# A change to a kernel

A Trainium2 kernel in raw Bass. Each change is traced through the code before it is run; then its result is given, and at the end why.

## The inputs

From the reference program:

~~~python
D_MODEL = 1024
BATCH = 1
SEQ = 256
DEPTH = 2
N_META = 16
N_A_LAYERS = DEPTH // 2
N_B_LAYERS = DEPTH - N_A_LAYERS
CONV_W = 3
N_HEADS = 8
QK_NOPE_DIM = 128
QK_ROPE_DIM = 64
V_DIM = 128
Q_RANK = 384
KV_RANK = 256
ROPE_THETA = 10000.0
Q_BLOCK = 128
N_GROUPS = 8
EXPERTS_PER_GROUP = 8
N_EXPERTS = N_GROUPS * EXPERTS_PER_GROUP
TOP_K_IN_GROUP = 2
D_EXPERT = 256
EXPERT_BLOCK = 128
NORM_EPS = 1e-6
MIX_WIDTH = 2 * D_MODEL
HEAD_DIM = 128
HGRN_WIDTH = MIX_WIDTH // 2
NSA_WIDTH = MIX_WIDTH - HGRN_WIDTH
HGRN_HEADS = HGRN_WIDTH // HEAD_DIM
NSA_HEADS = NSA_WIDTH // HEAD_DIM
NSA_KV_GROUPS = 2
NSA_HEADS_PER_GROUP = NSA_HEADS // NSA_KV_GROUPS
KV_WIDTH = NSA_KV_GROUPS * HEAD_DIM
N_BRANCHES = 3
HGRN_CHUNK = 64
CMP_BLOCK = 32
CMP_STRIDE = 16
SEL_BLOCK = 64
N_SELECT = 16
WINDOW = 512
ROPE_THETA_2 = 500000.0
ROT_DIM = HEAD_DIM // 4
FORCE_SCORE = 1e4
IN_COLS = sum(IN_SPLITS)
_drawn_inputs = setup_inputs
def setup_inputs(seed=0):
    out = dict(first_inputs(seed))
    for name, value in second_inputs(seed + 1).items():
        if name != "x":
            out[name + "_2"] = value
    return out
def setup_inputs(seed=0):
    import zlib
    import numpy as np
    out = dict(_drawn_inputs(seed))
    spreads = {}
    factors = {'kv_norm_g': 6.676,
     'ckv_norm_g': 6.503,
     'cq_norm_g': 8.0,
     'cmp_pos_k_2': 8.0,
     'cmp_b1_k_2': 64.0,
     'cmp_b1_v_2': 8.0}
    for name, (base, spread) in spreads.items():
        noise = np.random.default_rng([zlib.crc32(name.encode()), seed]).standard_normal(out[name].shape)
        drawn = base * np.exp(spread * noise) if base else spread * noise
        out[name] = __import__('jax').numpy.asarray(drawn.astype(out[name].dtype))
    for name, factor in factors.items():
        out[name] = (out[name] * factor).astype(out[name].dtype)
    return out
~~~

## The kernel

This version passes the check below. Parts that the changes do not touch are left out, as marked.

~~~python
from contextlib import ExitStack
import concourse.bass as bass
from concourse import mybir
F32 = mybir.dt.float32
BF16 = mybir.dt.bfloat16
F32R = mybir.dt.float32r
I32 = mybir.dt.int32
U32 = mybir.dt.uint32
ALU = mybir.AluOpType
ACT = mybir.ActivationFunctionType
AX = mybir.AxisListType.X
P = 128
D = 1024
DC = D // P
META = 16
SEQ = 256
T = META + SEQ
TT = 3
TP = TT * P
HEADS = 8
EPS = 1e-6
UNIT = 2048
RING = 6
PAIRS_OF_SLOTS = RING // 2
G = 8
EG = 8
NE = G * EG
QUADS = NE // 4
SLOT = 32
# ... lines 30 to 35 left out
NCMP = 15
# ... lines 37 to 40 left out
CONV_UNITS = 16
MLA_UNITS = 12
L2_UNITS = 42
FIRST_2 = CONV_UNITS + MLA_UNITS
ARENA = 28272
F_F, F_Q, F_NQ, F_KS, F_KW, F_KC, F_VC, F_HZ, F_NZ = 0, 8, 16, 24, 26, 28, 30, 32, 40
SPLITS = dict(hq=1024, hf=1024, hi=1024, hz=1024, nq=1024, kc=256, vc=256, ks=256, vs=256, kw=256, vw=256, ng=24, nz=1024)
def units_2():
    at, first = 0, {}
# ... lines 50 to 61 left out
U_HF, U_HI, U_KC, U_VC, U_KS, U_KW, U_NQ, U_VS, U_VW, U_NZ, U_HZ = 0, 8, 12, 13, 14, 15, 16, 20, 21, 22, 26
FIRST = [("unit", u) for u in range(U_HI)]
JOBS = [[("unit", U_HI), ("unit", U_HI + 1)],
        [("unit", U_KC), ("unit", U_HI + 2)],
        [("unit", U_VC), ("unit", U_HI + 3)],
        [("unit", U_KS), ("unit", U_NQ), ("c1", 0)],
# ... lines 68 to 74 stand in the diff
BEFORE_HEADS = [("unit", U_NZ), ("unit", U_HZ)]
IN_HEADS = [("unit", u) for u in (U_NZ + 1, U_HZ + 1, U_NZ + 2, U_HZ + 2, U_HZ + 3, U_NZ + 3)]
GATED = {1: (0, 1), 3: (2, 3), 4: (4,), 5: (5,)}
HGRN_AT = {1: 0, 2: 1, 4: 2, 5: 3}
MAKES = FIRST + [m for job in JOBS for m in job] + BEFORE_HEADS + IN_HEADS
def tiles_2():
    at, out = 0, {}
    for what, n in MAKES:
# ... lines 83 to 87 left out
    at, out = 0, {}
    for what, n in MAKES:
# ... lines 90 to 92 left out
FETCHED, LAST_FETCHED = fetched_2()
SPLIT_2 = [m[0] == "unit" for m in MAKES if m[0] in ("unit", "c1")] + [True] * 8
PLAN = [(n % PAIRS_OF_SLOTS, split, 16 * (n // PAIRS_OF_SLOTS + 1))
# ... lines 96 to 107 left out
    at, out = 0, {}
# ... lines 109 to 112 left out
CONST_AT, CONST_N = offsets(CONST)
# ... lines 114 to 118 left out
    def next(self, sem, k=1):
        self.seen[sem.name] = self.seen.get(sem.name, 0) + k
        self.eng.wait_ge(sem, self.seen[sem.name])
class Chain(Turns):
# ... lines 123 to 125 left out
    def link(self, ins, sem=None):
        sem = sem or self.sem
        ins.then_inc(sem, 1)
        self.next(sem)
def build(nc, h_in, consts_in, vecs_in, dense, experts, out):
    with ExitStack() as ctx:
# ... lines 132 to 140 left out
        consts = sb("consts", [P, CONST_N])
        vecs, vecs_parts = sb_both("vecs", [P, VEC_N])
        hT = sb("hT", [P, DC, T])
# ... lines 144 to 150 left out
        small = {n: sb(f"{n}_bf16", [P, P], BF16) for n in ("ident", "ones", "upper", "mask")}
# ... lines 152 to 155 left out
        at_flat = sb("at", [P, UNIT])
        b_at = at_flat[:, :].rearrange("p (k t) -> p k t", k=PAIRS)
        psum = ctx.enter_context(nc.psum_tensor("banks", [P, 8, 512], F32))
        flat = psum[:, :, :].rearrange("p b n -> p (b n)")
        def C(name):
            a, n = CONST_AT[name]
            return consts[:, a:a + n]
# ... lines 163 to 197 left out
        b2 = {n: sem(f"b2_{n}") for n in (
            "lb_d lb_e pj_done pj_copied ng_done gate_ready sig_done lin_ready ln_done lv_d lv_e lv_kq lv_mm lv_at "
            "av_done o_copied osq osum olog oroot o_h rope_done kp_ready crope_done cs_ready ce_done c1_exp c1_ready z_ready "
            "sc_done mx_ready e_done p_ready pt_done pta_copied ptb_copied pv_done o_n "
            "wo_done wo_copied x_new n_new oh_hi oh_lo on_hi on_lo at_zero g_hi").split()}
# ... lines 203 to 222 left out
        mo_xs, mo_st, mo_stw, mo_sw = a(DC, P), a(TT, 4, SLOT), a(TT, 4, SLOT), a(TP)
        mo_silu, mo_h, mo_ht, mo_y = a(2 * P), a(2 * P), a(2, P), a(D)
        mo_rank, mo_w, mo_tmp = a(TT, NE), a(TT, NE), a(TT, NE)
        r8 = [a(TT, 8) for _ in range(10)]
        r1 = [a(TT) for _ in range(10)]
# ... lines 228 to 261 left out
        b_at_0 = a.at
# ... lines 263 to 268 stand in the diff
        c1_parts = [x[:, HEADS * SEQ:HEADS * SEQ + P] for x in (hT[:, :, :].rearrange("p c t -> p (c t)"), x2_flat)]
# ... lines 270 to 272 left out
        b_lb, b_lbi, b_lbt, b_bl, n_gate = a(2, 8), a(2, 8), a(2, 8), a(8), a(2, 24)
# ... lines 274 to 276 left out
        b_ns = [p_parts[:, F_F:F_F + DC, :], n_parts]
        b_ohs = [p_parts[:, F_Q:F_Q + HEADS, :], p_parts[:, F_HZ:F_HZ + HEADS, :]]
# ... lines 279 to 283 left out
        n_kc, n_vc, n_crt = a(2, NCMP), a(2, P), a(2, NCMP)
# ... lines 285 to 290 left out
        def wide(v):
            return v.rearrange("p a b -> p (a b)")
        block = ctx.enter_context(nc.Block())
        @block.sync
        def _(sp):
# ... lines 296 to 299 left out
            for n, x in enumerate(tokens_in):
                sp.dma_start(wide(hT[:, :, :])[:, n * half:n * half + half], h_in[:, n * half:n * half + half]).then_inc(x, 16)
            free = [None] * RING
            n_dense = 0
            def load_dense(*uses):
                nonlocal n_dense
                for use in uses:
                    slot = PLAN[n_dense][0]
                    if free[PAIRS_OF_SLOTS + slot]:
                        sp.wait_ge(*free[PAIRS_OF_SLOTS + slot])
                    sp.dma_start(ring[:, slot, :], dense[n_dense]).then_inc(landed[slot], 16)
# ... lines 311 to 313 left out
            def experts_first(layer, units):
                for u in units:
                    slot = u if u < RING else u - RING
                    use = (free if u < RING else free_more)[slot]
                    if use:
                        sp.wait_ge(*use)
# ... lines 320 to 326 stand in the diff
                        sp.wait_ge(route["lg_done"], layer + 1)
# ... lines 328 to 386 left out
        def _(pe):
            t = Turns(pe)
            n_unit, n_tile, n_split = 0, 0, 0
            def mm(o, lhsT, rhs, k, n):
                return pe.matmul(o, lhsT, rhs, start=(k == 0), stop=(k == n - 1))
            def mm3(o, lhsT, rhs, k, n):
                pe.matmul(o, lhsT[0], rhs[0], start=(k == 0), stop=False)
                pe.matmul(o, lhsT[0], rhs[1], start=False, stop=False)
                return pe.matmul(o, lhsT[1], rhs[0], start=False, stop=(k == n - 1))
            def whole_unit(a, b):
                nonlocal n_unit
                (slot, _, count), n_unit = PLAN[n_unit], n_unit + 1
                pe.wait_ge(landed[slot], count)
# ... lines 400 to 408 left out
            def both(views, *index):
                return [x[(slice(None), *index)] for x in views]
            every = slice(None)
            def norm_sum(sq, n, w, bank):
                for c in range(n):
# ... lines 414 to 422 stand in the diff
                    yield
            def logits(layer, k):
                if k == 0:
                    pe.wait_ge(moe_sem[layer]["sw_ready"], 1)
                    mm(psum[:, 0, 0:TT * 73], C("ident"), mo_sw[:, 0:TT * 73], 0, 2)
                wr = V(f"wr{layer}").rearrange("p (k n) -> p k n", k=8)
                t.next(route["x_gain"])
                for i in range(TT):
                    pe.matmul(psum[:, 0, i * 72:i * 72 + 72], mo_n[:, k, i * P:i * P + P], wr[:, k, :],
                              start=False, stop=False)
                t.next(nrm_sq)
                for i in range(TT):
                    n = min(P, T - i * P)
                    m = pe.matmul(psum[0:n, 0, TT * 72 + i:TT * 72 + i + 1], squares[:, k, i * P:i * P + n], C("ones")[:, 0:1],
                                  start=False, stop=False)
                if k == 7:
                    m = mm(psum[:, 0, 0:TT * 73], C("ident"), mo_sw[:, 0:TT * 73], 1, 2)
                return m
# ... lines 441 to 455 left out
            def residual(layer, src, begin):
# ... lines 457 to 466 left out
                for u in range(1, 4):
                    w = unit(8, 256, begun=True)
                    for half in range(2):
# ... lines 470 to 472 left out
                        for k in range(8):
                            rest(half, k)
# ... lines 475 to 486 stand in the diff
                        w = unit(8, 256, begun=True)
                        if j == part == 0:
# ... lines 489 to 506 left out
            def moe(layer):
# ... lines 508 to 515 left out
                for i in range(TT + 1):
                    n = min(i, TT - 1) + 1
# ... lines 518 to 530 stand in the diff
                    pe.wait_ge(s["sw_ready"], i + 1)
                    for c in range(DC):
# ... lines 533 to 537 left out
                half = pe.value_load(n_iter[0:1, 2 + layer:3 + layer], min_val=QUADS // 2, max_val=QUADS * ROUNDS // 2)
                def quad(i, odd):
# ... lines 540 to 547 stand in the diff
                                          start=(k == 0), stop=(k == 7), tile_position=(0, 32 * e))
# ... lines 549 to 569 left out
                    quad(pair * 2 + 1, True)
# ... lines 571 to 576 stand in the diff
                    next(ready)
                    for c in range(2):
                        m = mm3(psum[:, c, 0:T], both(w, k, slice(c * P, c * P + P)), both(ml_kvs, k, every), k, 8)
# ... lines 580 to 595 left out
                mm(psum[:, 6, 0:T], C("rotm"), ml_kr, 0, 1).then_inc(ml["krot_done"], 1)
                n_out = 0
                def tile(n=4):
                    nonlocal n_out
                    if n_out >= n:
                        pe.wait_ge(ml["pj_copied"], n_out - n + 1)
                    n_out += 1
                    return 7 if n == 1 else (n_out - 1) % 4
# ... lines 604 to 666 left out
                for h in range(HEADS):
# ... lines 668 to 681 left out
                    if h == HEADS - 2:
                        pe.wait_ge(ml["pj_copied"], n_out)
# ... lines 684 to 696 left out
            def layer2(layer):
                nonlocal n_tile
# ... lines 699 to 704 stand in the diff
                    if fresh[k]:
                        t.next(x_lo)
                        fresh[k] = False
                def bank(only=None):
                    nonlocal n_tile
                    n_tile += 1
                    if only is None:
                        if n_tile > 4:
                            pe.wait_ge(b2["pj_copied"], n_tile - 4)
                        return (n_tile - 1 - first_tile) % 4
                    free = n_tile - (1 if only == 7 else 2)
                    pe.wait_ge(b2["pj_copied"], free)
                    return only
                def tile(u, half, only=None):
                    nonlocal w
                    if half == 0:
                        w = unit(8, 256, begun=True)
                    o = psum[:, bank(only), 0:SEQ]
                    cut = slice(half * P, half * P + P)
                    for k in range(8):
                        rest(half, k)
                        normed_2(k)
                        if UNITS_2[u][0] == "v":
                            m = mm3(o, both(b_ns, k, cut), both(w, k, every), k, 8)
                        else:
                            m = mm3(o, both(w, k, cut), both(b_ns, k, every), k, 8)
                    m.then_inc(b2["pj_done"], 1)
# ... lines 732 to 742 left out
                def make(what, n):
                    if what == "unit":
                        if n == FIRST[0][1]:
                            both_tiles(n)
                            return
                        tile(n, 0)
                        tile(n, 1)
                        return
                    if what == "rot":
                        pe.wait_ge(b2["pj_copied"], first_tile + MADE["unit", n])
                        src = b_p[0:32, UNITS_2[n][1]:UNITS_2[n][1] + 2, :]
                        m = mm(psum[0:32, bank(), :], C("rotn")[0:32, :], wide(src), 0, 1)
                    if what == "c1":
                        b = bank()
                        kv, part = n // 2, n % 2
                        if part == 0:
                            t.next(b2["kp_ready"])
                        v = whole_unit(16, P)
                        for k in range(16):
                            e = k % 4
                            m = pe.matmul(psum[SLOT * e:SLOT * e + 2 * NCMP, b, 0:P], wide(n_kp[kv][:, 16 * part + k]), v[:, k, :],
                                          start=(k < 4), stop=(k >= 12), tile_position=(0, SLOT * e))
                    if what == "c1sum":
                        o = psum[:, bank(), 0:2 * NCMP]
                        pe.wait_ge(b2["pj_copied"], first_tile + MADE["c1", 2 * n + 1])
                        for part in range(2):
                            m = mm(o, c1_parts[part], C("stack"), part, 2)
                    if what == "c2":
                        o = psum[:, bank(), :]
                        t.next(b2["c1_ready"])
                        if n == 0:
                            m = mm(o[:, 0:2 * NCMP], V(f"w2k{layer}"), wide(n_c1[0]), 0, 1)
                        else:
                            for g in range(2):
                                m = mm(o[0:NCMP, g * P:g * P + P], n_c1[1][:, g, :], V(f"w2v{layer}"), 0, 1)
                    if what == "crot":
                        o = psum[0:32, bank(), 0:2 * NCMP]
                        pe.wait_ge(b2["pj_copied"], first_tile + MADE["c2", 0])
                        m = mm(o, C("rotn")[0:32, :], wide(n_kc[0:32]), 0, 1)
                    m.then_inc(b2["pj_done"], 1)
                for m in FIRST[:4]:
# ... lines 784 to 794 stand in the diff
                    for m in JOBS[job]:
                        make(*m)
                    for part in range(2):
# ... lines 798 to 803 stand in the diff
                        for h in heads:
                            if job == 7:
                                m = mm(flat[:, 2048 + h * P:2048 + h * P + P], b_ke[:, h, 0:P], b_qe[:, h, P:SEQ], 0, 1)
# ... lines 807 to 811 left out
                def scores(h):
                    if h >= 2:
                        pe.wait_ge(b2["e_done"], HEADS * layer + h - 1)
                    for br, keys in ((0, F_KS), (1, F_KW)):
                        k = b_p[:, keys + h // 4, :]
                        for i, at, n in ((0, 0, P), (1, P, SEQ)):
                            b = 2 * (h % 2) + br
                            mm(psum[:, b, at:at + n], b_p[:, F_NQ + h, i * P:i * P + P], k[:, 0:n], 0, 2)
                            m = pe.matmul(psum[:, b, at + n - P:at + n], small["ident"][:, :], small["mask"][:, :], start=False, stop=True)
                    m.then_inc(b2["sc_done"], 1)
# ... lines 822 to 833 stand in the diff
                    v = [b_v[:, h // 2, i, (h % 2) * P:(h % 2) * P + P] for i in range(2)]
# ... lines 835 to 845 left out
                pe.wait_ge(b2["pj_copied"], n_tile)
# ... lines 847 to 905 left out
                        pe.wait_ge(b2["pj_copied"], n_tile)
# ... lines 907 to 938 left out
        def _(act):
# ... lines 940 to 949 left out
            def copy(o, i):
                return act.activation(o, i, ACT.Copy)
            to_split = [n for n, (_, split, _) in enumerate(PLAN) if split]
            def upper(last):
                while to_split and to_split[0] <= last:
                    slot, _, count = PLAN[to_split.pop(0)]
                    act.wait_ge(landed[slot], count)
                    copy(ring_parts[:, PAIRS_OF_SLOTS + slot, :], ring[:, slot, :]).then_inc(w_hi, 1)
# ... lines 958 to 987 left out
            def moe(layer):
# ... lines 989 to 999 left out
                for n in range(2):
                    act.wait_ge(route["dg_ready"], 2 * layer + n + 1)
                    act.activation(wide(r8[2 + 4 * n]), wide(r8[1 + 4 * n]), ACT.Exp).then_inc(route["exp_done"], 1)
                act.wait_ge(route["xr_done"], layer + 1)
                for i in range(TT):
# ... lines 1005 to 1012 stand in the diff
                with act.Fori(0, n) as i:
# ... lines 1014 to 1017 left out
                    copy(mo_sw[:, :], psum[:, 2, 0:TP]).then_inc(s["sw_ready"], 1)
                    act.wait_ge(s["used"], i * QU + 10)
                    copy(mo_y[:, 0:512], psum[:, 4, :]).then_inc(s["ya_ready"], 1)
# ... lines 1021 to 1028 left out
            def mla():
# ... lines 1030 to 1088 left out
                for h in range(HEADS):
                    t.next(ml["pt_done"])
                    pt, b = ml_pt[h % 2], 4 + h % 2
                    copy(pt[:, 0:2 * T - P], psum[:, b, 0:2 * T - P]).then_inc(ml["pt_copied"], 1)
                    n = T - 2 * P
                    copy(pt[0:n, 2 * T - P:2 * T - P + n], psum[0:n, b, 2 * T - P:2 * T - P + n]).then_inc(ml["pt_copied"], 1)
# ... lines 1095 to 1098 left out
                    if h == HEADS - 1:
                        upper(u + 10)
                    t.next(ml["pv_done"])
# ... lines 1102 to 1111 stand in the diff
                    n_tile += 1
                    if what == "unit":
                        kind, to = UNITS_2[n]
                        o = b_v[:, to, half, :] if kind == "v" else (b_ke if n < U_HF + 4 else b_p)[:, to + half, :]
                        m = copy(o, psum[:, b, 0:SEQ])
                    if what == "rot":
                        if n != U_KS:
                            t.next(b2["rope_done"])
                        m = copy(wide(n_rt[0:32]), psum[0:32, b, :])
                    if what == "c1":
                        for e in range(4):
                            rows = slice(SLOT * e, SLOT * e + 2 * NCMP)
                            m = copy(c1_parts[n % 2][rows, :], psum[rows, b, 0:P])
                    if what == "c1sum":
                        act.activation(wide(n_c1[n]), psum[:, b, 0:2 * NCMP], ACT.Identity, bias=V(f"b1{'kv'[n]}{layer}"))\
                           .then_inc(b2["pj_copied"], 1)
                        act.wait_ge(b2["pj_copied"], n_tile)
                        if n:
                            act.wait_ge(b2["c1_ready"], 2 * layer + 1)
                        act.activation(wide(n_ce), wide(n_c1[n]), ACT.Exp, scale=-1.0).then_inc(b2["c1_exp"], 1)
                        continue
                    if what == "c2":
                        if n == 0:
                            m = copy(wide(n_kc), psum[:, b, 0:2 * NCMP])
                        else:
                            m = copy(wide(n_vc[0:NCMP]), psum[0:NCMP, b, 0:2 * P])
                    if what == "crot":
                        m = copy(wide(n_crt[0:32]), psum[0:32, b, 0:2 * NCMP])
                    m.then_inc(b2["pj_copied"], 1)
            def layer2(layer):
# ... lines 1142 to 1146 left out
                for c in range(DC):
                    t.next(b2["n_new"])
                    copy(b_ns[0][:, c, :], b_n[:, c, :]).then_inc(x_hi, 1)
# ... lines 1150 to 1167 stand in the diff
                    land(*m, layer)
                half_d = [b_d[:, part * D:part * D + D] for part in range(2)]
                for job in range(9):
                    if job < 8:
                        for x in half_d:
                            t.next(b2["lv_d"])
                            act.activation(x, x, ACT.Exp).then_inc(b2["lv_e"], 1)
# ... lines 1175 to 1177 left out
                def gate(units):
                    for _, u in units:
                        act.wait_ge(b2["pj_copied"], LAYER_TILES * layer + MADE["unit", u])
# ... lines 1181 to 1193 left out
                act.activation(wide(n_cs), wide(n_cs), ACT.Exp).then_inc(b2["ce_done"], 1)
# ... lines 1195 to 1197 left out
                copy(wide(b_ke), flat[:, 2048:4096]).then_inc(b2["o_copied"], 1)
# ... lines 1199 to 1201 left out
                act.activation(wide(b_qe), flat[:, 2048:4096], ACT.Ln, scale=1.0 / P, bias=eps[:, :]).then_inc(b2["olog"], 1)
                t.next(b2["olog"])
                act.activation(wide(b_qe), wide(b_qe), ACT.Exp, scale=-0.5).then_inc(b2["oroot"], 1)
                exps(1)
# ... lines 1206 to 1215 stand in the diff
                        land(*IN_HEADS[h], layer, halves=(1,), only=7)
                    if h == 0:
                        gate(BEFORE_HEADS)
                    if h >= len(IN_HEADS):
# ... lines 1220 to 1241 stand in the diff
            moe(1)
            t.next(nrm_sum)
            act.activation(root[:, 0:SEQ], psum[:, 2, 0:SEQ], ACT.Sqrt, scale=1.0 / D, bias=eps_2[:, :]).then_inc(nrm_root, 1)
# ... lines 1245 to 1247 left out
        def _(gp):
# ... lines 1249 to 1251 left out
            def split_unit(n):
                slot = PLAN[n][0]
                gp.wait_ge(w_hi, n + 1)
                for at in (slice(0, UNIT // 2), slice(UNIT // 2, UNIT)):
# ... lines 1256 to 1262 stand in the diff
                gp.tensor_copy(hi, gates).then_inc(b2["g_hi"], 1)
                t.next(b2["g_hi"])
                lower(V(f"wng{layer}", vecs_parts), gates, hi).then_inc(b2["g_hi"], 1)
                t.next(b2["g_hi"])
                if layer:
                    gp.wait_ge(b2["av_done"], layer)
                gp.memset(wide(b_at), 0.0).then_inc(b2["at_zero"], 1)
                for h in range(HEADS):
# ... lines 1271 to 1276 left out
                    lower(b_ons[1][:, h, :], b_p[:, F_NZ + h, :], b_ons[0][:, h, :]).then_inc(b2["on_lo"], 1)
# ... lines 1278 to 1294 left out
        def _(v):
# ... lines 1296 to 1298 left out
            def lower_units(last):
                nonlocal n_split
                while n_split < len(to_split) and to_split[n_split] <= last:
                    if to_split[n_split] in BY_POOL:
                        n_split += 1
                        v.wait_ge(w_ready, 2 * n_split)
                        continue
                    slot, n_split = PLAN[to_split[n_split]][0], n_split + 1
                    v.wait_ge(w_hi, n_split)
                    for at in (slice(0, UNIT // 2), slice(UNIT // 2, UNIT)):
                        v.tensor_tensor(ring_parts[:, slot, at], ring[:, slot, at], ring_parts[:, PAIRS_OF_SLOTS + slot, at],
                                        ALU.subtract).then_inc(w_ready, 1)
# ... lines 1311 to 1323 left out
            def tt(o, a, b, op, sem=None):
                t.link(v.tensor_tensor(o, a, b, op), sem)
            def ts(o, a, s1, op1, s2=None, op2=None, sem=None):
                t.link(v.tensor_scalar(o, a, s1, s2, op1, op2) if op2 else v.tensor_scalar(o, a, s1, None, op1), sem)
            def stt(o, a, s, b, op1, op2, sem=None):
                t.link(v.scalar_tensor_tensor(o, a, s, b, op1, op2), sem)
            def red(o, a, op, sem=None):
                t.link(v.tensor_reduce(o, a, AX, op), sem)
            def rep(a, n):
                return a.unsqueeze(len(a.shape)).to_broadcast([*a.shape, n])
            def rep_mid(a, n):
                return a.unsqueeze(1).to_broadcast([a.shape[0], n, a.shape[1]])
            def residual(layer):
                s = moe_sem[layer]
                gain = V(f"ffn{layer}")
                for c in range(DC):
# ... lines 1340 to 1346 left out
                    if c == 2:
                        v.memset(mo_y[:, 0:512], 0.0).then_inc(s["ya_ready"], 1)
# ... lines 1349 to 1356 stand in the diff
                t.link(v.memset(cv_z[:, 0:2], 0.0))
# ... lines 1358 to 1364 left out
                for j in range(4):
                    lower_units(3 * j + 3)
                    for half in range(2):
# ... lines 1368 to 1371 left out
                        ts(cv_t, cv_z[:, 0:T], cw[:, 0, c:c + 1], ALU.mult)
# ... lines 1373 to 1379 stand in the diff
                if layer == 0:
# ... lines 1381 to 1391 left out
                gmax, gsum, pg = r1[0], r1[1], r1[2]
# ... lines 1393 to 1396 left out
                part = flat_tmp.rearrange("p (t g e) -> p t g e", t=TT, g=G)
# ... lines 1398 to 1401 left out
                prob, one, two = r8[6], r8[7], r8[8]
# ... lines 1403 to 1410 left out
                def over_groups(o, src, sem=None):
                    tt(o.rearrange("p t (g e) -> p t g e", g=G), rep(grp, 8),
                       src.unsqueeze(2).to_broadcast([P, TT, G, 8]), ALU.mult, sem)
# ... lines 1414 to 1425 stand in the diff
                def slots(quad4, base):
                    which = rep(mo_rank[:, :, bass.ds(quad4, 4)], SLOT)
# ... lines 1428 to 1430 left out
                def add(i, c):
                    v.wait_ge(s["cmb_done"], i * DC + c + 1)
                    v.tensor_tensor(hT[:, c, :], hT[:, c, :], psum[:, 6 + c % 2, 0:T], ALU.add).then_inc(s["add_done"], 1)
# ... lines 1434 to 1439 left out
                t.link(v.tensor_copy(n_iter[:, 2 + layer:3 + layer], r_c))
# ... lines 1441 to 1446 stand in the diff
                    ts(g_both[:, :], g_both[:, :], EPS, ALU.add)
                    t.link(v.tensor_copy(g_squares, rep(g_both[:, :], P)), both_gains)
# ... lines 1449 to 1451 left out
                with v.Fori(0, n) as i:
                    v.wait_ge(s["st_ready"], i + 1)
# ... lines 1454 to 1460 stand in the diff
                    v.tensor_tensor(mo_h, mo_silu, psum[:, 3, 256:512], ALU.mult).then_inc(s["h_ready"], 1)
                    v.wait_ge(s["ht_done"], i + 1)
                    v.tensor_copy(wide(mo_ht), psum[:, 3, 0:256]).then_inc(s["ht_ready"], 1)
# ... lines 1464 to 1473 left out
            def rope(x, rot, cos, sin, tmp, sem=None):
                tt(tmp, rot, sin, ALU.mult)
                tt(x, x, cos, ALU.mult)
                tt(x, x, tmp, ALU.add, sem)
            def mla():
# ... lines 1479 to 1519 left out
                for h in range(HEADS):
                    if h + 1 < HEADS:
                        probs(h + 1)
                    if h + 2 < HEADS:
# ... lines 1524 to 1530 stand in the diff
                tt(b_bl, lg[:, 0], lg[:, 1], ALU.max)
                tt(b_lbt, lg, rep_mid(b_bl, 2), ALU.subtract, b2["lb_d"])
# ... lines 1533 to 1541 left out
            def both_norms():
# ... lines 1543 to 1545 left out
                for c in range(DC + 1):
                    if c < DC:
                        v.scalar_tensor_tensor(b_n[:, c, :], h[:, c, :], g_both[:, c:c + 1], root[:, 0:SEQ], ALU.mult, ALU.mult)\
                         .then_inc(b2["n_new"], 1)
                    if c:
# ... lines 1551 to 1556 stand in the diff
                    m = v.scalar_tensor_tensor(x2[:, c, :], h[:, c, :], V("fing")[:, c:c + 1], root_x, ALU.mult, ALU.mult)
                m.then_inc(b2["x_new"], DC)
# ... lines 1559 to 1561 left out
            def layer2(layer):
                made = LAYER_TILES * layer
                def landed_by(what, n):
                    v.wait_ge(b2["pj_copied"], made + MADE[what, n])
                at = FIRST_2 + L2_UNITS * layer
                if layer:
# ... lines 1568 to 1574 stand in the diff
                tt(b_g, b_g, rep(b_lbi[:, layer], SEQ), ALU.mult)
                lower_units(at + 6)
# ... lines 1577 to 1729 left out
                for h in range(HEADS):
# ... lines 1731 to 1738 left out
                    v.tensor_copy(pt[0:NCMP, 1, 3 * P:4 * P], psum[0:NCMP, 5, 3 * P:4 * P]).then_inc(b2["ptb_copied"], 1)
# ... lines 1740 to 1744 left out
                    if h + 2 < HEADS:
# ... lines 1746 to 1752 stand in the diff
                t.link(v.reciprocal(root[:, 0:SEQ], root[:, 0:SEQ]))
                gain = V(f"post{layer}")
                for c in range(DC + 1):
# ... lines 1756 to 1758 left out
                    if c:
# ... lines 1760 to 1765 stand in the diff
            mla()
# ... lines 1767 to 1790 left out
    def rotation(half, heads=1):
# ... lines 1792 to 1797 left out
    def tables(theta, dim, at, heads=1):
# ... lines 1799 to 1809 left out
def laid_out(x):
# ... lines 1811 to 1846 left out
        for what, n in MAKES:
# ... lines 1848 to 1856 left out
    both = np.stack([gate, up], axis=5).transpose(0, 1, 3, 4, 2, 5, 6).reshape(2, QUADS, 8, P, UNIT)
# ... lines 1858 to 1872 left out
~~~

## The check

Each version is built for the chip and then run in the instruction-level simulator with its race detector on. The run must end, and the outputs must be finite and agree with the reference within bounds. A version can fail by a data race, a semaphore race, a deadlock, NaN or inf, wrong values, a read of memory that it has not written, or a refusal by the build. The simulator fills memory that was never written with NaN and refuses most reads of bytes that still belong to an earlier tile.

## Change 1, to the kernel above

~~~diff
--- before.py
+++ after.py
@@ -68,7 +68,7 @@
         [("unit", U_NQ + 1), ("c1", 1), ("rot", U_KS), ("rot", U_NQ)],
         [("unit", U_NQ + 2), ("c1sum", 0), ("c1", 2), ("rot", U_NQ + 1)],
         [("unit", U_NQ + 3), ("unit", U_KW), ("c1", 3), ("rot", U_NQ + 2)],
-        [("c1sum", 1), ("rot", U_NQ + 3), ("unit", U_VS), ("rot", U_KW)],
+        [("unit", U_VS), ("c1sum", 1), ("rot", U_NQ + 3), ("rot", U_KW)],
         [("c2", 0), ("c2", 1), ("unit", U_VW), ("crot", 0)]]
 POSITIONS = {2: 0, 3: 1}
 SPLIT_AT = {0: (1, 1), 1: (1, 1), 2: (1, 1), 3: (1, 1), 4: (0, 1), 5: (0, 1), 6: (1, 1), 7: (0, 1)}
@@ -263,6 +263,7 @@
         b_n, b_p, b_v = a(DC, SEQ), a(48, SEQ), a(6, 2, SEQ)
         over = a.at
         b_g, b_k, b_b, b_ke, b_qe = (a(HEADS, SEQ) for _ in range(5))
+        gate_rows = b_qe[0:24, 0, :]
         n_rt = a(2, SEQ)
         n_c1, n_ce = [a(2, NCMP), a(2, NCMP)], a(2, NCMP)
         b_d = hT[:, :, :].rearrange("p c t -> p (c t)")[:, 0:HEADS * SEQ]
@@ -320,7 +321,7 @@
                     sp.dma_start(expert_slot(u), experts[layer, 0, u]).then_inc(moe_sem[layer][f"landed{u}"], 16)
             def load_experts(layer):
                 m = moe_sem[layer]
-                experts_first(layer, range(RING))
+                experts_first(layer, [u for slot in (1, 2, 0) for u in (slot, PAIRS_OF_SLOTS + slot)])
                 sp.wait_ge(pr_done, 8 * layer + 8)
                 for u in range(TWICE, QU):
                     if u == 10:
@@ -414,9 +415,9 @@
                     t.next(nrm_sq)
                     m = mm(psum[:, bank, 0:w], C("ones"), sq[:, c, :], c, n)
                 m.then_inc(nrm_sum, 1)
-            def keep_clock(bank, n):
+            def keep_clock(bank, n, wide_=512):
                 for _ in range(n):
-                    mm(psum[:, bank, :], C("ones"), consts[:, 0:512], 0, 1)
+                    mm(psum[:, bank, 0:wide_], C("ones"), consts[:, 0:wide_], 0, 1)
             def split(n):
                 for _ in range(n):
                     t.next(x_lo)
@@ -475,12 +476,13 @@
                             m = mm3(psum[:, RESIDUAL[layer][c % 4], 0:T], both(w, k, slice(half * P, half * P + P)),
                                     both(src, k, every), k, 8)
                         m.then_inc(pr_done, 1)
-                        logits(layer, c - 2)
-                logits(layer, DC - 2)
+                        for k in (0, 1) if c == 2 else (c - 1,):
+                            logits(layer, k)
                 logits(layer, DC - 1).then_inc(route["lg_done"], 1)
             def conv():
                 t.next(const_in, 32)
                 norm_sum(squares, DC, T, 7)
+                keep_clock(6, 12, 256)
                 ready = split(DC)
                 for j in range(4):
                     for part in range(3):
@@ -518,13 +520,15 @@
                     for j in range(n):
                         m = mm(psum[:, 7, i * NE:i * NE + NE], small["upper" if j == i else "ones"][:, :], chosen[:, j, :], j, n)
                 m.then_inc(route["rank_done"], 1)
+                keep_clock(0, 1)
                 pe.wait_ge(route["xr_ready"], layer + 1)
                 def prep(n):
                     pe.wait_ge(s["st_ready"], n)
                     for c in range(DC):
                         for i in range(TT):
                             m = mm(flat[:, c * P:c * P + P], mo_row[:, i, c * P:c * P + P], wide(mo_st[:, i]), i, TT)
-                    m.then_inc(s["prep_done"], 1)
+                        if c % 4 == 3:
+                            m.then_inc(s["prep_done"], 1)
                 def combine(i):
                     pe.wait_ge(s["ya_ready"], i + 1)
                     pe.wait_ge(s["yd_ready"], i + 1)
@@ -540,8 +544,9 @@
                     def weights(u):
                         pe.wait_ge(s[f"landed{u}"], i * 16 + 16)
                         return expert_slot(u, odd).rearrange("p (e n) -> p e n", e=4)
-                    pe.wait_ge(s["xs_ready"], i + 1)
                     for k in range(8):
+                        if k % 4 == 0:
+                            pe.wait_ge(s["xs_ready"], i * 2 + (k // 4 + 1))
                         w = weights(k)
                         for e in range(4):
                             m = pe.matmul(psum[32 * e:32 * e + 32, 3, :], mo_xs[:, k, 32 * e:32 * e + 32], w[:, e, :],
@@ -571,6 +576,7 @@
                 combine(half * 2)
             def mla():
                 norm_sum(squares, DC, T, 5)
+                keep_clock(6, 4)
                 ready = split(DC)
                 w = unit(8, 256)
                 for k in range(8):
@@ -699,6 +705,7 @@
                 first_tile = n_tile
                 if layer:
                     norm_sum(b_qe, DC, SEQ, 7)
+                    keep_clock(6, 4)
                 fresh = [True] * DC
                 w = None
                 def normed_2(k):
@@ -784,11 +791,16 @@
                     make(*m)
                 wng = [x.rearrange("p (k n) -> p k n", k=8) for x in (wng_hi[:, :], V(f"wng{layer}", vecs_parts))]
                 pe.wait_ge(b2["g_hi"], 2 * layer + 2)
+                for k in range(8):
+                    m = mm3(psum[0:24, 4, 0:SEQ], both(wng, k, every), both(b_ns, k, every), k, 8)
+                m.then_inc(b2["ng_done"], 1)
+                for m in FIRST[4:6]:
+                    make(*m)
+                t.next(b2["gate_ready"])
                 for i in range(2):
-                    for k in range(8):
-                        m = mm3(psum[:, 4, i * 24:i * 24 + 24], both(b_ns, k, slice(i * P, i * P + P)), both(wng, k, every), k, 8)
+                    m = pe.transpose(psum[:, 5, i * 24:i * 24 + 24], gate_rows[:, i * P:i * P + P], C("ident")[0:24, 0:24])
                 m.then_inc(b2["ng_done"], 1)
-                for m in FIRST[4:]:
+                for m in FIRST[6:]:
                     make(*m)
                 t.next(b2["gate_ready"])
                 for job in range(9):
@@ -798,6 +810,9 @@
                         heads = range(4 * part, 4 * part + 4)
                         if job:
                             pe.wait_ge(b2["lv_at"], 18 * layer + 2 * job - (part == 0 and job < 8))
+                        if job == 7 and part == 0:
+                            pe.wait_ge(b2["pj_copied"], n_tile - 3)
+                            keep_clock((n_tile - first_tile) % 4, 1)
                         if job < 8:
                             t.next(b2["lv_kq"])
                         keys, queries = (b_ke, b_qe) if job < 8 else (b_k, b_p[:, F_Q:F_Q + HEADS])
@@ -822,12 +837,14 @@
                 t.next(b2["rope_done"], 6)
                 t.next(b2["crope_done"])
                 pe.wait_ge(b2["pj_copied"], n_tile)
-                for i in range(2):
+                def compressed_scores(i):
                     for h in range(HEADS):
-                        m = mm(psum[:, i, 3 * P + h * NCMP:3 * P + (h + 1) * NCMP], b_p[:, F_NQ + h, i * P:i * P + P],
-                               n_kc[:, h // 4, :], 0, 1)
+                        mm(psum[:, i, 3 * P + h * NCMP:3 * P + (h + 1) * NCMP], b_p[:, F_NQ + h, i * P:i * P + P],
+                           n_kc[:, h // 4, :], 0, 1)
+                compressed_scores(0)
+                tile(BEFORE_HEADS[0][1], 0, 2)
+                compressed_scores(1)
                 scores(0)
-                tile(BEFORE_HEADS[0][1], 0, 2)
                 tile(BEFORE_HEADS[0][1], 1, 3)
                 t.next(b2["lv_at"], 18)
                 for h in range(HEADS):
@@ -1005,8 +1022,9 @@
                     m = act.activation(mo_row[:, i, :], flat[:, 512 + i * D:512 + i * D + D], ACT.Copy, scale=r_t[:, i:i + 1])
                 m.then_inc(route["xr_ready"], 1)
                 def tokens(n):
-                    act.wait_ge(s["prep_done"], n)
-                    copy(wide(mo_xs), flat[:, 0:D]).then_inc(s["xs_ready"], 1)
+                    for half in range(2):
+                        act.wait_ge(s["prep_done"], n * 2 + (half - 1))
+                        copy(wide(mo_xs[:, 4 * half:4 * half + 4, :]), flat[:, half * 512:half * 512 + 512]).then_inc(s["xs_ready"], 1)
                 tokens(1)
                 act.wait_ge(route["iter_ready"], layer + 1)
                 n = act.value_load(n_iter[0:1, layer:layer + 1], min_val=QUADS, max_val=QUADS * ROUNDS)
@@ -1102,10 +1120,12 @@
                     copy(ml_os[0][:, h, :], psum[:, 6, 0:T])
                     copy(ml_o[:, h, :], psum[:, 6, 0:T]).then_inc(ml["o_ready"], 1)
             n_tile = 0
-            def land(what, n, layer, halves=(0, 1), only=None):
+            def upper_ahead(what, n, layer):
+                upper(FIRST_2 + L2_UNITS * layer + FETCHED[what, n] + 2)
+            def land(what, n, layer, halves=(0, 1), only=None, ahead=True):
                 nonlocal n_tile
-                if what in ("unit", "c1") and 0 in halves:
-                    upper(FIRST_2 + L2_UNITS * layer + FETCHED[what, n] + 2)
+                if what in ("unit", "c1") and 0 in halves and ahead:
+                    upper_ahead(what, n, layer)
                 for half in halves if what == "unit" else (0,):
                     b = (n_tile - LAYER_TILES * layer) % 4 if only is None else only
                     t.next(b2["pj_done"])
@@ -1150,18 +1170,21 @@
                 if layer == 0:
                     t.next(nrm_sum)
                     act.activation(root_x, psum[:, 5, 0:SEQ], ACT.Sqrt, scale=1.0 / D, bias=eps[:, :]).then_inc(nrm_root, 1)
-                    t.next(b2["lb_d"])
-                    act.activation(wide(b_lbt), wide(b_lbt), ACT.Exp).then_inc(b2["lb_e"], 1)
                 for m in FIRST[:4]:
+                    if layer == 0 and m == FIRST[2]:
+                        t.next(b2["lb_d"])
+                        act.activation(wide(b_lbt), wide(b_lbt), ACT.Exp).then_inc(b2["lb_e"], 1)
                     land(*m, layer)
                 f = wide(b_ke)
                 act.wait_ge(b2["pj_copied"], LAYER_TILES * layer + 8)
                 act.activation(wide(b_g), f, ACT.Sigmoid)
                 act.activation(wide(b_k), f, ACT.Sigmoid, scale=-1.0).then_inc(b2["sig_done"], 1)
                 t.next(b2["ng_done"])
-                act.activation(wide(n_gate), psum[:, 4, 0:48], ACT.Sigmoid).then_inc(b2["gate_ready"], 1)
+                act.activation(gate_rows, psum[0:24, 4, 0:SEQ], ACT.Sigmoid).then_inc(b2["gate_ready"], 1)
                 for m in FIRST[4:6]:
                     land(*m, layer)
+                t.next(b2["ng_done"])
+                copy(wide(n_gate), psum[:, 5, 0:48]).then_inc(b2["gate_ready"], 1)
                 t.next(b2["lin_ready"])
                 act.activation(wide(b_g), wide(b_g), ACT.Ln).then_inc(b2["ln_done"], 1)
                 for m in FIRST[6:]:
@@ -1206,10 +1229,16 @@
                 for h in range(HEADS):
                     pt = n_pt[h % 2]
                     if h < len(IN_HEADS):
-                        land(*IN_HEADS[h], layer, halves=(0,), only=7)
+                        land(*IN_HEADS[h], layer, halves=(0,), only=7, ahead=False)
                     t.next(b2["pt_done"])
                     copy(pt[:, 0, 0:3 * P], psum[:, 4, 0:3 * P]).then_inc(b2["pta_copied"], 1)
                     copy(pt[0:NCMP, 0, 3 * P:4 * P], psum[0:NCMP, 4, 3 * P:4 * P]).then_inc(b2["pta_copied"], 1)
+                    if h in HGRN_AT:
+                        t.next(b2["o_h"])
+                        at = HGRN_AT[h]
+                        copy(b_ohs[0][:, 2 * at:2 * at + 2, :], b_p[:, F_HZ + 2 * at:F_HZ + 2 * at + 2, :]).then_inc(b2["oh_hi"], 1)
+                    if h < len(IN_HEADS):
+                        upper_ahead(*IN_HEADS[h], layer)
                     if h + 2 < HEADS:
                         exps(h + 2)
                     if h < len(IN_HEADS):
@@ -1220,22 +1249,20 @@
                         upper(FIRST_2 + L2_UNITS * layer + LAST_FETCHED + h - len(IN_HEADS) + 2)
                     if h in GATED:
                         gate([IN_HEADS[n] for n in GATED[h]])
-                    if h in HGRN_AT:
-                        t.next(b2["o_h"])
-                        at = HGRN_AT[h]
-                        copy(b_ohs[0][:, 2 * at:2 * at + 2, :], b_p[:, F_HZ + 2 * at:F_HZ + 2 * at + 2, :]).then_inc(b2["oh_hi"], 1)
                     t.next(b2["o_n"])
                     copy(b_ons[0][:, h, :], b_p[:, F_NZ + h, :]).then_inc(b2["on_hi"], 1)
                 upper(FIRST_2 + L2_UNITS * layer + LAST_FETCHED + 4)
                 upper(FIRST_2 + L2_UNITS * layer + LAST_FETCHED + 5)
                 for c in range(DC):
-                    upper(FIRST_2 + L2_UNITS * layer + LAST_FETCHED + 6 + c // 2)
+                    upper(FIRST_2 + L2_UNITS * layer + LAST_FETCHED + 6 + min(c // 2, 2))
                     if c == DC - 2:
                         root_table()
                     act.wait_ge(b2["wo_done"], 16 * layer + DC + c + 1)
                     square(b_qe[:, c, :], psum[:, c, 0:SEQ])
                     copy(b_p[:, c, :], psum[:, c, 0:SEQ]).then_inc(b2["wo_copied"], 1)
                 norm_root(D, SEQ, 0, loaded=True)
+                if layer == 0:
+                    upper(FIRST_2 + L2_UNITS * layer + LAST_FETCHED + 9)
             conv()
             moe(0)
             mla()
@@ -1256,7 +1283,7 @@
                     lower(ring_parts[:, slot, at], ring[:, slot, at], ring_parts[:, PAIRS_OF_SLOTS + slot, at]).then_inc(w_ready, 1)
             def layer2(layer):
                 if layer:
-                    gp.wait_ge(b2["ng_done"], layer)
+                    gp.wait_ge(b2["ng_done"], 2 * layer)
                 else:
                     t.next(b2["n_new"], DC)
                 gates, hi = V(f"wng{layer}"), wng_hi[:, :]
@@ -1349,8 +1376,8 @@
                         v.memset(mo_y[:, 512:1024], 0.0).then_inc(s["yd_ready"], 1)
                     tt(hT[:, c, :], hT[:, c, :], psum[:, RESIDUAL[layer][c % 4], 0:T], ALU.add, pr_add)
                     v.tensor_scalar(mo_n[:, c, 0:T], hT[:, c, :], gain[:, c:c + 1], None, ALU.mult).then_inc(route["x_gain"], 1)
-                    if c == 3:
-                        lower_units((CONV_UNITS, FIRST_2)[layer] - 1)
+                    if c in (1, 3):
+                        lower_units((CONV_UNITS, FIRST_2)[layer] - 2 + c // 2)
             def conv():
                 v.memset(eps_2[:, :], EPS * EPS)
                 t.link(v.memset(eps[:, :], EPS), eps_set)
@@ -1373,7 +1400,7 @@
                         for k in range(1, 3):
                             stt(cv_t, cv_z[:, k:T + k], cw[:, k, c:c + 1], cv_t, ALU.mult, ALU.add)
                         tt(cv_yt[:, c, :], cv_t, psum[:, (6 * j + half) % 8, 0:T], ALU.mult, cv_y)
-                    lower_units(min(3 * j + 5, CONV_UNITS - 2))
+                    lower_units(min(3 * j + 5, CONV_UNITS - 3))
                 residual(0)
             def moe(layer):
                 s = moe_sem[layer]
@@ -1414,12 +1441,6 @@
                 over_groups(chosen[:, :, :], r8[0], route["route_ready"])
                 red(gsum, r8[2], ALU.add)
                 ts(r1[7], r1[6], 1.0, ALU.add)
-                tt(r1[7], r1[7], gsum, ALU.mult)
-                t.link(v.reciprocal(pg, r1[7]))
-                tt(two, two, rep(r1[6], 8), ALU.mult)
-                tt(one, one, two, ALU.add)
-                tt(one, one, rep(pg, 8), ALU.mult)
-                over_groups(mo_w, one)
                 v.wait_ge(route["rank_done"], layer + 1)
                 rank = psum[:, 7, 0:TT * NE].rearrange("p (t n) -> p t n", t=TT)
                 stt(mo_rank, rank, 1.0, chosen[:, :, :], ALU.add, ALU.mult, s["add_done"])
@@ -1441,6 +1462,12 @@
                 ts(r_c, r_c, -2.0, ALU.add)
                 t.link(v.tensor_copy(n_last[:, layer:layer + 1], r_c))
                 t.link(v.tensor_copy(n_iter[:, layer:layer + 1], r_n), route["iter_ready"])
+                tt(r1[7], r1[7], gsum, ALU.mult)
+                t.link(v.reciprocal(pg, r1[7]))
+                tt(two, two, rep(r1[6], 8), ALU.mult)
+                tt(one, one, two, ALU.add)
+                tt(one, one, rep(pg, 8), ALU.mult)
+                over_groups(mo_w, one)
                 if layer:
                     v.wait_ge(route["xr_done"], layer + 1)
                     tt(g_both[:, :], V("fing"), V("fing"), ALU.mult)
@@ -1454,7 +1481,7 @@
                     v.wait_ge(s["stw_done"], i + 1)
                     v.tensor_tensor(mo_stw, mo_st, rep(mo_w[:, :, bass.ds((i % QUADS) * 4, 4)], SLOT), ALU.mult)\
                      .then_inc(s["stw_ready"], 1)
-                    v.wait_ge(s["prep_done"], i + 1)
+                    v.wait_ge(s["prep_done"], i * 2 + 2)
                     v.wait_ge(s["stw_ready"], i + 1)
                     slots(((i + 1) % QUADS) * 4, ((i + 1) // QUADS) * SLOT)
                     v.wait_ge(s["silu_done"], i + 1)
@@ -1524,7 +1551,7 @@
                         maxima(h + 2)
                     if h in (2, 4):
                         lower_units(CONV_UNITS + 7 + h // 2)
-                lower_units(FIRST_2 - 2)
+                lower_units(FIRST_2 - 3)
                 residual(1)
             def bounds():
                 lg = V("lbl").rearrange("p (l c) -> p l c", l=2)
@@ -1551,6 +1578,8 @@
                         t.next(x_hi)
                         v.tensor_tensor(b_ns[1][:, c - 1, :], b_n[:, c - 1, :], b_ns[0][:, c - 1, :], ALU.subtract).then_inc(x_lo, 1)
                 t.next(b2["n_new"], DC)
+            def carried():
+                h = hT[:, :, META:T]
                 t.next(nrm_root)
                 t.link(v.reciprocal(root_x, root_x))
                 for c in range(DC):
@@ -1568,7 +1597,9 @@
                     norm(x2, DC, SEQ, [(b_n, V(f"pre{layer}"), b2["n_new"], b_ns)])
                 else:
                     both_norms()
-                if layer == 0:
+                    lower_units(at + 2)
+                    carried()
+                    lower_units(at + 3)
                     bounds()
                 lower_units(at + 5)
                 t.next(b2["sig_done"])
@@ -1746,7 +1777,7 @@
                         maxima(h + 2)
                     lower_next(1)
                     output(h)
-                lower_units(at + LAST_FETCHED + 7 + (2 if layer == 0 else 0))
+                lower_units(at + LAST_FETCHED + 7 + (1 if layer == 0 else 0))
                 t.next(b2["wo_copied"], DC)
                 y = b_p[:, 0:DC, :]
                 t.next(nrm_root)
@@ -1760,6 +1791,8 @@
                         t.next(dve_chain)
                         v.tensor_tensor(x2[:, c - 1, :], x2[:, c - 1, :], y[:, c - 1, :], ALU.add).then_inc(b2["x_new"], 1)
                 t.next(b2["x_new"], DC)
+                if layer == 0:
+                    lower_units(at + LAST_FETCHED + 9)
             flat_tmp = wide(mo_tmp)
             conv()
             moe(0)
~~~

### Trace

1. Hunks in order.
 - JOBS[7]: VS moves ahead of c1sum 1.
 - `gate_rows` aliases b_qe[0:24, 0, :].
 - `experts_first` takes slots 1,4,2,5,0,3.
 - `keep_clock` gains a width; new calls write bank 6 (conv, mla, layer 2), bank 0 (moe) and a rotating bank (job 7).
 - logits run one chunk behind the residual instead of two.
 - prep_done and xs_ready count two per quad.
 - The gate product becomes [24, 256] in bank 4, then two transposes go to bank 5; ng_done and gate_ready count two per layer.
 - Compressed scores are split around a tile.
 - ACT: tokens in halves, `ahead`, the lb_d wait moved, the o_h wait moved, one upper moved.
 - Pool waits ng_done 2*layer.
 - DVE: lower_units limits, mo_w moved, prep_done wait, `carried` split out.

2. JOBS[7]. MADE and FETCHED are built from MAKES, and only VS in this job is fetched, so fetch numbers stay. PE and ACT both iterate JOBS. The relative order c1sum 1, rot NQ+3, rot KW is kept, so rope_done and c1_ready turns keep their order. PE now needs VS lowered before c1sum 1. The DVE lines that lower it are left out.

3. Expert order. Last dense unit of conv is 15, slot 15 % 3 = 0; 14 is slot 2, 13 is slot 1. For mla 27 is slot 0. Each slot still waits on its own `free` pair and increments its own landed{u}. Closed.

4. logits. At c=2: k=0,1; c=3: 2; c=7: 6; then 7: eight calls, ordered. logits(1) at c=2 needs x_gain 2, produced by DVE at c=1 from pr_done 2, already issued. DVE at c=1 now lowers unit 16-2+0=14, at c=3 unit 15. PE chunks 2,3 use unit 13, which `CONV_UNITS - 3` = 13 covers; chunks 4,5 use 14, chunks 6,7 use 15. Unit 15 needs slot 0 back from unit 12, which serves chunks 0,1. No cycle. For layer 1: 25, 26, 27 likewise.

5. Could a clock matmul hit a bank being read? Conv bank 6: consts are awaited by `t.next(const_in, 32)`, and the printed code shows no earlier bank 6 user. Mla bank 6: the last combine is read by DVE adds of hT; squares of hT follow those adds, and norm_sum waits all eight nrm_sq. Layer 2, layer 1: ACT copied every wo bank before x_new, then squares, then nrm_sq. Ordered. Moe bank 0: it held logits. The rank matmuls before it read `chosen`, derived from those logits, and ranking follows route_ready. The exact reads of bank 0 are in left-out lines; the printed data flow puts them before `chosen`. The next writer, prep, is on PE too.

6. Job 7: wait pj_copied ≥ n_tile-3, bank (n_tile-first_tile) % 4. The tile numbered n_tile-3 used (n_tile-3-1-first_tile) % 4, the same bank, and the next bank() call would demand the same count. Closed.

7. Quads. prep(1): c=0..3 fill bank 0 (flat 0:512), inc to 1; c=4..7 fill bank 1, inc to 2. tokens(1): waits 1*2-1=1 and 1*2+0=2; copies k 0..3 from bank 0 and 4..7 from bank 1, so PE writing bank 1 beside the first copy is a different bank. quad i=0 waits xs_ready 1 at k=0 and 2 at k=4; i=5 waits 11 and 12. mo_xs overwrite: the printed k loop reads mo_xs and has met the full xs_ready count by k=4. A prep placed after that loop puts both its incs behind the reads, matmuls completing in program order (the Trainium skill's TensorE page). DVE waits i*2+2, the whole prep, before changing mo_st.

8. psum[0:24,4,0:256]: lhsT [128,24] F32R, rhs [128,256] F32R, 256 fp32 in one bank. ACT writes gate_rows after ng_done 1, increments gate_ready 1; PE meets it after FIRST[4:6] and transposes [24,128] with a 24x24 identity into [128,24], twice. A start there clears bits, not data (the Trainium skill's PSUM page), and nothing accumulates. ACT waits ng_done 2, copies, gate_ready 2; PE awaits it before the jobs. The layout of n_gate, token partitions by 24, is unchanged. Layer 1 gives 3 and 4. PE has no cycle: ACT lands FIRST[4:6] between the two waits.

9. Could b_qe be in use then? In layer 1 PE's norm_sum read it earlier than ng_done on PE. In layer 0 carried precedes lb_d on DVE, and ACT passed lb_d first. Later, ln_done follows the n_gate copy on ACT, so any DVE use of b_qe built on the logs follows the transposes. A DVE wait on gate_ready, were it at the old count, would still be covered by such later ACT waits. Bank 5's norm sum in layer 0 was read by ACT before any landing.

10. Pool: for layer 1 waits ng_done 2, after both products of layer 0, whose readers of wng_hi preceded the first. Closed.

11. lb_d. DVE: lower(at+2), carried, lower(at+3), bounds. upper(at+2) comes at landing FIRST[0], upper(at+3) at landing FIRST[1]; at+3 needs at's slot, freed by PE's first unit, lowered already. ACT then waits lb_d; DVE reaches it. Landing units 0 and 1 into b_ke may overlap carried, which reads hT and V, takes the reciprocal of root_x in place and writes x2; where root_x lies and the last lines of carried are left out.

12. Heads. ACT now waits o_h before upper_ahead and exps(h+2). The hz unit for at=1 is gated at h=1 and asked at h=2; at=2 gated at 3, asked at 4; at=3 gated at 4, asked at 5. Inputs are thus ready one head before. Whether DVE makes o_h before its lower_next is left out. Unit h itself was uppered two ahead.

13. Compressed scores: banks 0 and 1 columns 384:504, then scores(0) in the same banks below 384; the intervening tile is bank 2, free since pj_copied n_tile. Its unit NZ is uppered at the landing of VW; the DVE lowering point is left out.

14. Layer end: unit LAST_FETCHED+9 is uppered after norm_root, lowered after x_new; its landing needs only a PE slot freed in the wo work. DVE needs +8 by then, uppered at c=4. mo_w: computed by DVE before its own loop, its only printed reader; inputs are exp results not rewritten in printed lines.

15. No printed line gives a fault. The riskiest new access is gate_rows in b_qe, closed by the second ng_done wait before the copy and Ln. Residual risk is a cycle through left-out DVE lowering lines. The forecast is a pass.

Verdict before the run: it passes the check (chance of passing: 77 in 100).

### Result

The version passed the check. It also gave the right result on a Trainium2 chip.

## Why change 1 passed

A near version deadlocked:

~~~text
DeadlockException: Deadlock detected!
simulate(): machine quiescent with 41 timeline(s) still parked — deadlock:
  core 0 I-10803: parked on SemWait { wait: SyncWait { sync_type: semaphore, id: 248, ant_name: Some("b2_on_hi"), wait_mode: sem_ge_imm, wait_value: Some(1), wait_reg: None }, receive_overhead_ns: 35 }
  core 0 I-11871: parked on SemWait { wait: SyncWait { sync_type: semaphore, id: 109, ant_name: Some("w_hi"), wait_mode: sem_ge_imm, wait_value: Some(31), wait_reg: None }, receive_overhead_ns: 7 }
[cut]
~~~

From that version to this one:

~~~diff
--- before.py
+++ after.py
@@ -1171,7 +1171,8 @@
                     t.next(nrm_sum)
                     act.activation(root_x, psum[:, 5, 0:SEQ], ACT.Sqrt, scale=1.0 / D, bias=eps[:, :]).then_inc(nrm_root, 1)
-                    t.next(b2["lb_d"])
-                    act.activation(wide(b_lbt), wide(b_lbt), ACT.Exp).then_inc(b2["lb_e"], 1)
                 for m in FIRST[:4]:
+                    if layer == 0 and m == FIRST[2]:
+                        t.next(b2["lb_d"])
+                        act.activation(wide(b_lbt), wide(b_lbt), ACT.Exp).then_inc(b2["lb_e"], 1)
                     land(*m, layer)
                 f = wide(b_ke)
~~~

The easiest place to break is the start of layer 2 for layer 0, where ACT and DVE feed each other. DVE now runs `lower_units(at + 2)`, `carried()`, `lower_units(at + 3)` and only then `bounds()`, which gives `lb_d`. Here at = 28, so the first call needs unit 30 copied, a wait for `w_hi` 31. ACT makes that copy inside `land`, through `upper_ahead`: for FIRST[0] it is `upper(28 + 0 + 2)`.

The near version put `t.next(b2["lb_d"])` before every landing. ACT then waited for `bounds()` while DVE waited for ACT's copy of unit 30. The message shows a wait on `w_hi` for 31; its owner is likely DVE. The park on `b2_on_hi` at 1 is likely Pool, downstream.

In the passing version `if layer == 0 and m == FIRST[2]:` lets ACT land FIRST[0] and FIRST[1] first. These give `upper(30)` and `upper(31)`, so both DVE calls, needing 31 and 32, can finish. Unit 31 takes slot 1 from unit 28, which PE consumes after `both_norms()` and the lowering of unit 28 itself, neither of which needs `lb_d`. The rule comes from the code: waits in two in-order streams must not form a cycle. The message confirms it.

The trace in hindsight. The forecast was right. Step 11 decided it: it places both copies before the `lb_d` wait and traces the slot that unit 31 needs.
Step 10 is false in "after both products of layer 0": `ng_done` 1 follows the one product and 2 the two transposes.
Step 13 is false in "uppered at the landing of VW": `land` copies two ahead, so VS brings NZ and VW brings HZ.
Steps 2, 5, 11, 12 and 13 left points to left-out lines: DVE lowering, bank 0 readers, the place of `root_x`. The pass settles these for the simulated check, and the chip run gave the right result.

To carry over. When a wait is moved ahead of, or behind, calls that also prefetch or copy weight units, count the highest unit the other engine must have before it can signal that wait, and check that this engine copies it first.
